# A change to a kernel

A Trainium2 kernel in Tile. Each change is traced through the code before it is run; then its result is given, and at the end why.

## The inputs

From the reference program:

~~~python
D_MODEL = 1024
BATCH = 1
SEQ = 256
DEPTH = 1
BLOCK = 128
EPS = 1e-6
MLA_HEADS = 8
MLA_NOPE = 64
MLA_ROPE = 32
MLA_V = 64
MLA_KV_RANK = 256
ROPE_THETA = 10000.0
DIL_PATTERNS = ((128, 1), (512, 4), (2048, 16))
N_DIL_GROUPS = 3
DIL_HEADS = 8
DIL_HEAD_DIM = 64
N_EXPERT_GROUPS = 4
EXPERTS_PER_GROUP = 8
N_EXPERTS = N_EXPERT_GROUPS * EXPERTS_PER_GROUP
TOP_K_EXPERT = 2
D_FF_EXPERT = 256
MLA_Q_COLS = MLA_HEADS * (MLA_NOPE + MLA_ROPE)
DIL_COLS = 3 * N_DIL_GROUPS * DIL_HEADS * DIL_HEAD_DIM
GATE_COLS = 2 * D_MODEL
IN_COLS = MLA_Q_COLS + MLA_KV_RANK + MLA_ROPE + DIL_COLS + GATE_COLS
DEPTH_2 = 2
HEAD_DIM = 128
MOBA_HEADS = 4
RET_HEADS = 4
MOBA_BLOCK = 256
MOBA_TOPK = 3
MOBA_QCHUNK = 32
RET_CHUNK = 128
CONV_WIDTH = 3
PEER_HEADS = 8
PEER_NKEYS = 128
PEER_NEXPERTS = PEER_NKEYS * PEER_NKEYS
PEER_TOPK = 16
PEER_DKEY = 256
PEER_TOKCHUNK = 128
N_EVEN = (DEPTH_2 + 1) // 2
N_ODD = DEPTH_2 // 2
MOBA_W = MOBA_HEADS * HEAD_DIM
RET_W = RET_HEADS * HEAD_DIM
def setup_inputs(seed=0):
    out = dict(first_inputs(seed))
    for name, value in second_inputs(seed + 1).items():
        if name != "x":
            out[name + "_2"] = value
    return out
def setup_inputs(seed=0):
    import zlib
    import numpy as np
    out = dict(_drawn_inputs(seed))
    spreads = {}
    factors = {'b_gate': 8.0,
     'q_norm_mla': 5.386,
     'k_norm_mla': 4.509,
     'q_norm_dil': 8.0,
     'b_router_group': 24.736,
     'b_router_expert': 3.621,
     'norm_ffn_2': 5.43,
     'final_norm_2': 8.004}
    for name, (base, spread) in spreads.items():
        noise = np.random.default_rng([zlib.crc32(name.encode()), seed]).standard_normal(out[name].shape)
        drawn = base * np.exp(spread * noise) if base else spread * noise
        out[name] = jnp.asarray(drawn.astype(out[name].dtype))
    for name, factor in factors.items():
        out[name] = (out[name] * factor).astype(out[name].dtype)
    return out
~~~

## The kernel

This version passes the check below. Parts that the changes do not touch are left out, as marked.

~~~python
import math
from contextlib import ExitStack
import numpy as np
import concourse.bass as bass
import concourse.tile as tile
from concourse import mybir
from concourse._compat import with_exitstack
F32 = mybir.dt.float32
F32R = mybir.dt.float32r
F16 = mybir.dt.float16
I32 = mybir.dt.int32
U32 = mybir.dt.uint32
# ... lines 13 to 17 left out
D = 1024
KD = 8
# ... lines 20 to 32 left out
G_OFF = {}
# ... lines 34 to 106 left out
        of, n = G_OFF[name]
# ... lines 108 to 144 left out
class Stream:
# ... lines 146 to 154 left out
        self.seq, self.end = [], {}
# ... lines 156 to 158 left out
        self.at, self.raw, self.parts = 0, [], []
        self.hook = None
        self.slots, self.cuts, self.cut, self.joins = [], [], [], {}
# ... lines 162 to 165 left out
    def more_cuts(self, phase, pool, n):
        for _ in range(n):
            tags = [f"w{c}{len(self.cuts)}" for c in "hl"]
            self.cuts.append((self.end[phase] if phase else len(self.seq),
                              lambda tags=tags: [pool.tile([128, 1024], F32R, name=t, tag=t) for t in tags]))
    def join(self, phase, n, cut):
        self.joins[n] = (self.end[phase], cut)
    def load(self, most=None):
        stop = len(self.seq) if most is None else min(len(self.raw) + most, len(self.seq))
        while len(self.raw) < stop:
# ... lines 176 to 179 left out
            slot = self.slots.pop(0)
            raw = slot[1]()
            n, j = self.seq[i]
            src = self.k.io[n][j]
            raw = raw[:, :src.shape[1]]
            self.k.nc.sync.dma_start(raw, src)
            self.raw.append((raw, slot))
    def ahead(self, n=None):
        self.load()
        while len(self.parts) < min(self.at + (n or len(self.seq)), len(self.seq)):
            if len(self.parts) in self.joins:
                self.cuts.insert(0, self.joins.pop(len(self.parts)))
            if not self.cuts:
                break
            raw, slot = self.raw[len(self.parts)]
            end, cut = self.cuts.pop(0)
            if end <= len(self.parts):
                continue
            hi, lo = (p[:, :raw.shape[1]] for p in cut())
            self.k.split_to(hi, lo, raw)
            self.parts.append((hi, lo))
            self.cut.append((end, cut))
            self.slots.append(slot)
            self.load()
    def __call__(self, n, j, ahead=True):
# ... lines 205 to 208 left out
        if i:
            self.cuts.append(self.cut[i - 1])
        if ahead:
            self.ahead()
        self.at += 1
        return self.parts[i]
class Tasks:
    def __init__(self, lanes=None):
        self.lanes, self.active, self.queue = lanes, [], []
    def add(self, g):
        self.queue.append(g)
    def step(self):
        while self.queue and (self.lanes is None or len(self.active) < self.lanes):
            self.active.append(self.queue.pop(0))
        for g in list(self.active):
            try:
                next(g)
# ... lines 226 to 230 left out
class Places:
    def __init__(self, make, names):
        self.make, self.free = make, list(names)
    def now(self):
        name = self.free.pop(0)
        return Place(name, self.make(name))
    def take(self, n=1):
        while len(self.free) < n:
            yield
        return [self.now() for _ in range(n)]
    def give(self, *places):
        self.free += [p.name for p in places]
class K:
    NEXT = {"block1": "norm_attn", "moe": "norm_ffn", "even": "mix0", "peer0": "ffn0", "odd": "mix1",
            "peer1": "ffn1", "final": None, None: None}
    def __init__(self, tc, ctx, io, out, phases, stop=None):
        self.tc, self.nc, self.io, self.out, self.stop = tc, tc.nc, io, out, stop
        self.ring = ctx.enter_context(tc.tile_pool(name="ring", bufs=1))
        self.keep = ctx.enter_context(tc.tile_pool(name="keep", bufs=1))
# ... lines 250 to 256 left out
    def split_to(self, hi, lo, x):
        self.nc.scalar.activation(hi, x, AF.Copy)
        self.nc.vector.tensor_tensor(lo, x, hi.bitcast(F32), op=OP.subtract)
    def layout(self, ring):
        self.ring_at, self.ring_n = (self.ring_at if ring == self.ring_n else 0), ring
        self.banks = Places(self.bank, [f"p{j}" for j in range(ring, 8)])
    def narrow(self):
        self.upper.close()
        self.pu = self.upper.enter_context(self.tc.tile_pool(name="pu", bufs=1, space=PSUM))
    def bank(self, name):
        pool = self.ps if name < "p4" else self.pu
        return pool.tile([128, 512], F32, name=name, tag=name, bufs=1)
    def double(self, name):
        return self.pu.tile([128, 1024], F32, name=name, tag=name, bufs=1)
    def mm(self):
        self.ring_at += 1
        return self.bank(f"p{self.ring_at % self.ring_n}")
# ... lines 274 to 288 left out
    def load_consts(self, pool, first, last, queue=None):
        a, b = C_OFF[first][0], sum(C_OFF[last])
# ... lines 291 to 295 left out
    def gain(self, name, j=0, n=1):
        o, _ = G_OFF[name]
        return self.g[:, o + j:o + j + n]
    def setup(self):
        nc, keep = self.nc, self.keep
        self.x = keep.tile([128, KD, T], F32, name="x")
# ... lines 302 to 304 left out
        for k in range(0, KD, 2):
# ... lines 306 to 317 left out
    def operands(self):
        self.xh, self.xl = (self.keep.tile([128, KD, T], F32R, name=n, tag=n) for n in ("xh", "xl"))
    def fplace(self, tag):
        return self.fp.tile([128, 1024], F32, name=tag, tag=tag)
    def front(self, pool):
# ... lines 323 to 326 left out
        self.idr = pool.tile([128, 128], F32R, name="idr")
        self.nc.scalar.activation(self.idr, self.id, AF.Copy)
        if "moe" in self.w.end:
            self.w.more("moe", [lambda j=j: pool.tile([128, 1024], F32, name=f"rawf{j}") for j in range(3)])
    def start(self, pool, ev):
        self.begin(None)
        for p in range(4):
            self.w.ahead(min(p + 1, 3))
            ev.add(self.finish(p, lambda: pool.tile([128, 2, T], F32, name="sq2", bufs=3), late=6))
            ev.step()
    def warm_up(self, pool):
        t = pool.tile([128, T], F32, name="warmx")
        self.nc.vector.memset(t, 0.0)
        b = self.bank("p0")
        for _ in range(5):
            self.nc.tensor.matmul(b[:, :T], self.ones, t, start=True, stop=True)
    def begin(self, phase):
        self.name = self.NEXT[self.following[phase]]
        self.n = self.keep.tile([128, 2, KD, T], F32R if self.name else F32, name="n", tag="P0")
# ... lines 346 to 348 left out
    def finish(self, p, sq, add=None, late=0):
        nc = self.nc
        ms = slice(2 * p, 2 * p + 2)
        if add is not None:
            for part, dst in add if isinstance(add, list) else [(add, self.x[:, ms])]:
                nc.vector.tensor_tensor(dst, part, dst, op=OP.add)
# ... lines 355 to 358 left out
        for m in range(2 * p, 2 * p + 2):
            nc.scalar.activation(self.n[:, 0, m], self.x[:, m], AF.Copy, scale=self.gain(self.name, m))
# ... lines 361 to 367 left out
        if late:
            for _ in range(late):
# ... lines 370 to 375 left out
    def out_proj(self, w, parts, phase, sq, ready=lambda half: True):
        acc = []
        for half in range(2):
            for c in range(4):
# ... lines 380 to 382 left out
                while not half and not self.banks.free:
                    self.w.hook()
                if not half:
                    acc.append(self.banks.now())
# ... lines 387 to 414 left out
    def rms(self, parity=False, eps=None):
        nc, mm = self.nc, self.nc.tensor.matmul
        self.rr = None
        b = self.banks.now()
# ... lines 419 to 426 left out
        if eps is not None:
            nc.vector.tensor_scalar(eps, ss, EPS / D, EPS * EPS, op0=OP.mult, op1=OP.add)
        self.rsqrt(self.rt, ss, D, (s[:, 2:4], s[:, 4:6]))
# ... lines 430 to 433 left out
        dst, src = r, b.t[:, T:]
        if parity:
            dst, src = dst.rearrange("p (n c) -> p n c", c=2), src.rearrange("p (c n) -> p n c", c=2)
        nc.scalar.activation(dst, src, AF.Copy)
        self.banks.give(b)
        self.rr = r
    def normed(self, pool):
        nc, name = self.nc, self.name
        old = None
        for k in range(KD + 1):
            if k < KD:
                xn = pool.tile([128, T], F32, name="xn", bufs=2)
                nc.vector.scalar_tensor_tensor(xn, self.x[:, k], self.gain(name, k), self.rr, op0=OP.mult, op1=OP.mult)
                nc.scalar.activation(self.xh[:, k], xn, AF.Copy)
# ... lines 448 to 451 left out
    def three(self, out, w, x, first, last):
        mm = self.nc.tensor.matmul
        mm(out, w[0], x[0], start=first, stop=False)
        mm(out, w[0], x[1], start=False, stop=False)
        mm(out, w[1], x[0], start=False, stop=last)
    def xpart(self, k):
        return self.xh[:, k], self.xl[:, k]
    def projT(self, out, w, xp=None, nk=KD, w0=0):
# ... lines 460 to 463 left out
    def projT2(self, outs, ws, shared):
        for k in range(0, KD, 2):
            for out, w in zip(outs, ws):
                for i in (k, k + 1):
                    s = slice(i * 128, (i + 1) * 128)
                    self.acc3(out, (w[0][:, s], w[1][:, s]), self.operand(i), i == 0, i == KD - 1, shared and out is outs[1])
# ... lines 470 to 480 left out
    def to_bank(self, dst, out, scale=None):
        for t in range(2):
            if scale is None:
                self.nc.scalar.activation(dst[:, t], out[t].t, AF.Copy)
            else:
                self.nc.scalar.activation(dst[:, t], out[t].t, AF.Copy, scale=scale[:, t:t + 1])
        self.banks.give(*out)
# ... lines 488 to 490 left out
    def causal2(self, qT, kT, v, put, dv, ready, slack=False):
        nc, mm = self.nc, self.nc.tensor.matmul
        S = yield from self.banks.take(2)
# ... lines 494 to 502 left out
        self.banks.give(*S)
        parts = ((slice(0, 128), 0), (slice(128, 384), 2))
        for c, o in parts:
            nc.vector.tensor_reduce(st[:, o:o + 2], p[:, :, c], axis=AX.X, op=OP.max)
# ... lines 507 to 520 left out
        pt = yield from self.banks.take(2)
# ... lines 522 to 528 left out
        for j in range(2):
            nc.scalar.activation(pts[:, j], pt[j].t[:, :384], AF.Copy)
        self.banks.give(*pt)
# ... lines 532 to 535 left out
        po, = yield from self.banks.take()
# ... lines 537 to 543 left out
    def dil_head(self, hp, j, qk, v, put, ready, pair):
        nc, mm = self.nc, self.nc.tensor.matmul
        r = slice(j * 64, (j + 1) * 64)
        q, k = ([qk[r, c, g * 4 + hp] for g in range(3)] for c in range(2))
        S = yield from self.banks.take(2)
# ... lines 549 to 561 left out
        self.banks.give(*S)
        nc.vector.tensor_reduce(st[:, 0:2], p, axis=AX.X, op=OP.max)
# ... lines 564 to 573 left out
        pt = yield from self.banks.take(2)
# ... lines 575 to 581 left out
        for t in range(2):
            nc.scalar.activation(pts[:, t], pt[t].t.rearrange("p (b n) -> p b n", b=4), AF.Copy)
        self.banks.give(*pt)
# ... lines 585 to 589 left out
        if not pair:
            pair += yield from self.banks.take()
# ... lines 592 to 599 left out
        pair.append(j)
        last = len(pair) == 3
        yield
        if last:
            yield from put(pair[0])
    def angles(self, pos, gains, out, pool):
# ... lines 606 to 612 left out
        n, red = (pool.tile([128, 2, 2, 16], F32, name=x) for x in ("turn", "red"))
        for i, shift in enumerate((0.25, 0.0)):
# ... lines 615 to 620 left out
        src = ang[:, None].to_broadcast([128, 2, 2, 16])
        for c in (6.28125, c2, 2 * math.pi - 6.28125 - c2):
            nc.vector.scalar_tensor_tensor(red, n, -c, src, op0=OP.mult, op1=OP.add)
            src = red
# ... lines 625 to 627 left out
        cs = pool.tile([128, 2, 2, 16], F32, name="cs")
        nc.scalar.activation(cs, red, AF.Sin)
        yield
        for q in range(2):
            g = gains[:, 32 * q:32 * q + 32].rearrange("p (j f) -> p j f", j=2)
            both = lambda a: a[:, :, None, :].to_broadcast([128, 2, 2, 16])
            nc.vector.tensor_tensor(out[:, q, 0].rearrange("p c (j f) -> p c j f", j=2), both(cs[:, 0]),
                                    g[:, None].to_broadcast([128, 2, 2, 16]), op=OP.mult)
            for j, s in ((0, -1.0), (1, 1.0)):
                nc.vector.scalar_tensor_tensor(out[:, q, 1, :, 16 * j:16 * j + 16], cs[:, 1], s,
                                               g[:, None, 1 - j].to_broadcast([128, 2, 16]), op0=OP.mult, op1=OP.mult)
    def put(self, i, dv=64, parity=False):
        def g(po):
            n = 1 if dv == 64 else 2
            src, hi, lo = po.t[:, :n * T], self.xh[:, i:i + n], self.xl[:, i:i + n]
            if parity:
                src = src.rearrange("p (c n) -> p c n", c=2)
                hi, lo = (a[:, 0].rearrange("p (n c) -> p c n", c=2) for a in (hi, lo))
            else:
                src = src.rearrange("p (j t) -> p j t", j=n)
            self.nc.scalar.activation(hi, src, AF.Copy)
            yield
            self.nc.vector.tensor_tensor(lo, src, hi.bitcast(F32), op=OP.subtract)
            self.banks.give(po)
        return g
    def grab(self, n):
        while len(self.banks.free) < n:
            self.w.hook()
        return [self.banks.now() for _ in range(n)]
    def block1(self):
        nc, tc = self.nc, self.tc
        mm = nc.tensor.matmul
        def st(j):
            return self.w("wA", j)
        with tc.tile_pool(name="b1", bufs=1) as pool:
# ... lines 663 to 689 left out
            def tokens(name, j, n, ahead=None):
                out = self.grab(2)
                for c in range(4):
                    w = self.w(name, j + c)
                    for kk in range(2):
                        k, s = 2 * c + kk, slice(kk * n, (kk + 1) * n)
                        xh, xl = self.operand(k)
                        for t, ts in enumerate(parity):
                            self.three(out[t].t[:, :n], (xh[:, ts], xl[:, ts]), (w[0][:, s], w[1][:, s]), k == 0, k == 7)
                return out
            def squares(b, h, d, eps):
# ... lines 701 to 705 left out
                nc.vector.tensor_reduce(s[:, 0], sq.rearrange("p c (h d) -> p c h d", h=h), axis=AX.X, op=OP.add)
# ... lines 707 to 720 left out
            def turned(src, n, out):
                yield
                for i in range(0, n, 4):
                    bs = yield from self.banks.take(2)
                    for j in range(4):
                        for c in range(2):
                            x = src(i + j, c)
# ... lines 728 to 732 left out
                    self.banks.give(*bs)
# ... lines 734 to 736 left out
            def latent(b):
# ... lines 738 to 754 left out
                self.banks.give(*b)
                yield
                b, = yield from self.banks.take()
# ... lines 758 to 763 left out
                for m in range(2):
                    nc.scalar.activation(in_order(ch)[:, m], bv[:, m], AF.Copy, scale=self.gain("norm_ckv", m))
# ... lines 766 to 769 left out
                self.banks.give(b)
# ... lines 771 to 773 left out
                nc.vector.tensor_reduce(kss, k2, axis=AX.X, op=OP.add)
                nc.vector.tensor_scalar(kss, kss, 1.0 / 96, EPS, op0=OP.mult, op1=OP.add)
                rotate(krot[:, :, None, :], 1, 1)
            def query(h, b):
# ... lines 778 to 784 left out
                self.banks.give(*b)
                rotate(qn[:, :, :, 64:], 0, 4)
                yield
                yield from turned(lambda i, c: qn[:, c, i], 4, lambda i, t: nc.scalar.activation(
                    in_order(qT[:96, h + i:h + i + 2]), in_order(t[:96]), AF.Copy, scale=sc[:96, 3:4]))
            def key(b):
                r = yield from squares(b, 8, 64, kss)
                for h in (0, 4):
# ... lines 793 to 799 left out
                    if h:
                        self.banks.give(*b)
                    yield
                    yield from turned(lambda i, c: kn[:, c, i], 4, lambda i, t: nc.scalar.activation(
                        in_order(kT[:96, h + i:h + i + 2]), in_order(t[:96]), AF.Copy, scale=self.gain("kg")[:96]))
# ... lines 805 to 827 left out
            def dil(u, b):
# ... lines 829 to 834 left out
                self.banks.give(*b)
                yield
                def out(i, t):
                    for j in range(2):
                        hp, n = divmod(4 * u + i + j, 6)
                        nc.scalar.activation(qk[:, n // 3, n % 3 * 4 + hp], t[:, j * T:(j + 1) * T], AF.Copy,
# ... lines 841 to 857 left out
            next(rms)
# ... lines 859 to 871 left out
            def dil_values(c, pv):
                yield from self.to_bank(vd[c], pv, self.rt)
                v_done.append(c)
# ... lines 875 to 877 left out
            def gate(m, b):
                nc.vector.tensor_tensor(gt[:, m:m + 2], b.t.rearrange("p (j t) -> p j t", j=2),
                                        self.rr[:, None, :].to_broadcast([128, 2, T]), op=OP.mult)
                self.banks.give(b)
# ... lines 882 to 889 left out
            if "moe" in self.w.end:
                self.w.more("moe", [lambda n=n: self.fplace(n) for n in EARLY])
            gv = gt.rearrange("p (a m) t -> p a m t", a=2)
            mg = pool.tile([128, 2, KD, T], F32R, name="mg", tag="qk")
            def merge(m, pa):
# ... lines 895 to 898 left out
                nc.scalar.activation(mg[:, 0, m], a[:, 0], AF.Copy)
# ... lines 900 to 910 left out
            if "moe" in self.w.end:
                xr = [self.keep.tile([128, 2, 1024], F32, name="xr", tag=n) for n in ("xh", "xl")]
                self.w.more("moe", [lambda x=x, j=j: x[:, j] for x in xr for j in range(2)])
            self.out_proj(lambda j: st(62 + j), lambda k: (mg[:, 0, k], mg[:, 1, k]), "block1",
                          lambda: scratch("sq", 512).rearrange("p (j t) -> p j t", j=2))
    def moe(self):
        nc, tc = self.nc, self.tc
        mm = nc.tensor.matmul
        wM = lambda j: self.w("wM", j, j < 190)
        with tc.tile_pool(name="moe", bufs=1) as pool:
# ... lines 921 to 927 stand in the diff
            def big():
# ... lines 929 to 937 stand in the diff
                    self.three(pl[:, :T], (w[0][:, ws], w[1][:, ws]), self.npart(k), k == 0, k == 7)
            def turn_x(c):
                for q in range(2):
                    for t in range(2):
                        pt = self.mm()
                        for j in range(4):
                            mm(pt[:, j * 128:(j + 1) * 128], self.n[:, q, 4 * c + j, t * 128:(t + 1) * 128], idr,
                               start=True, stop=True)
                        nc.scalar.activation(nT[:, q, t, c * 512:(c + 1) * 512], pt, AF.Copy)
# ... lines 947 to 957 left out
            nc.scalar.activation(sd, pr[:, 0:2], AF.Sqrt, bias=self.eps, scale=1.0 / D)
            nc.vector.tensor_scalar(v, pr[:, 0:2], 1.0 / D, EPS, op0=OP.mult, op1=OP.add)
# ... lines 960 to 972 left out
            for t in range(2):
                nc.vector.max(m8[:, t], lg[:, t, 0:8])
            for t in range(2):
                nc.vector.max_index(i8[:, t], m8[:, t], lg[:, t, 0:8])
            nc.vector.tensor_copy(gi, i8[:, :, 0])
# ... lines 978 to 983 stand in the diff
            mm(pk[:, 4:8], before, mask[:, 1], start=False, stop=True)
            mm(pk[:, 8:12], self.ones, mask[:, 0], start=True, stop=False)
            mm(pk[:, 8:12], self.ones, mask[:, 1], start=False, stop=True)
            ex = pool.tile([128, 2, 4], F32, name="ex")
            nc.vector.tensor_tensor(ex, lg[:, :, 0:4], m8[:, :, 0:1].to_broadcast([128, 2, 4]), op=OP.subtract)
            nc.scalar.activation(ex, ex, AF.Exp)
            pen = pool.tile([128, 2, 4], F32, name="pen")
            nc.vector.tensor_scalar(pen, mask, 1.0, -NEG, op0=OP.subtract, op1=OP.mult)
            mk = pool.tile([128, 2, 4], F32, name="mk")
# ... lines 993 to 998 stand in the diff
                                            op0=OP.is_equal, op1=OP.mult)
            places(0)
            el = pool.tile([128, 2, 4, 8], F32, name="el")
            for t in range(2):
# ... lines 1003 to 1010 left out
            ed = pool.tile([128, 2, 2], F32, name="ed")
            nc.vector.tensor_tensor(ed, e8[:, :, 0:2], e8[:, :, 0:1].to_broadcast([128, 2, 2]), op=OP.subtract)
            nc.scalar.activation(ed, ed, AF.Exp)
            self.preload(AF.Silu)
# ... lines 1015 to 1040 stand in the diff
            nc.vector.tensor_tensor(gs, gs, r, op=OP.mult)
            nc.vector.tensor_tensor(ed, ed, gs[:, :, None].to_broadcast([128, 2, 2]), op=OP.mult)
            comb = pool.tile([128, 2, 4, 9], F32, name="comb")
            cb = pool.tile([128, 2, 2, 32], F32, name="cb")
            for t in range(2):
# ... lines 1046 to 1053 left out
            nc.vector.tensor_reduce(cm, pk[:, 8:12], axis=AX.X, op=OP.max)
            nc.vector.tensor_scalar(over, cm, 128.5, None, op0=OP.is_gt)
            def weights(g):
                po = self.mm()
                for t in range(2):
                    mm(po[:, t * 128:(t + 1) * 128], OH[:, g, t], idr, start=True, stop=True)
                for t in range(2):
                    mm(po[:, T:T + 9], OH[:, g, t].bitcast(F32), comb[:, t, g], start=t == 0, stop=t == 1)
                ot = pool.tile([128, T], F32R, name="ot", bufs=2)
                oc = pool.tile([128, 9], F32, name="oc", bufs=2)
                nc.scalar.activation(ot, po[:, :T], AF.Copy)
                nc.scalar.activation(oc, po[:, T:T + 9], AF.Copy)
                return ot, oc
            def up(n, half, X, pg):
                for c in (0, 1) if half == 0 else (2, 3):
                    w = wM(6 * n + c)
                    for kk in range(2):
                        k = 2 * c + kk
                        ws = slice(kk * 512, kk * 512 + 512)
                        self.three(pg, (X[0][:, k], X[1][:, k]), (w[0][:, ws], w[1][:, ws]), k == 0, k == 7)
# ... lines 1074 to 1080 left out
            def turn(he):
                pt = self.mm()
                for k in range(2):
                    nc.tensor.transpose(pt[:, k * 128:(k + 1) * 128], he[:, k * 128:(k + 1) * 128], self.id)
                hh = pool.tile([128, 256], F32R, name="hh", bufs=2)
                hl = pool.tile([128, 256], F32R, name="hl", bufs=2)
                nc.scalar.activation(hh, pt[:, :256], AF.Copy)
                nc.vector.tensor_tensor(hl, pt[:, :256], hh.bitcast(F32), op=OP.subtract)
# ... lines 1089 to 1121 stand in the diff
            y, ys, wt = {}, {}, {}
            for n in range(33):
                g, e = n // 8, n % 8
                if n < 32:
                    pg = self.mm()
                    up(n, 0, X[g], pg)
                if n == 1:
# ... lines 1129 to 1134 stand in the diff
                    self.preload()
                if n == 0:
                    up(n, 1, X[g], pg)
                    pg0 = pg
                elif n < 32:
# ... lines 1140 to 1151 stand in the diff
                    sc = scatter(ys.pop(g - 1), wt[g - 1][0])
                if 2 <= e <= 5 and 8 < n < 32:
                    d = self.x[:, 2 * e - 4:2 * e - 2]
                    nc.vector.tensor_tensor(d, d, next(sc), op=OP.add)
                if n > 0:
                    q = (n - 1) // 8
                    if (n - 1) % 8 == 0:
# ... lines 1159 to 1182 stand in the diff
        sm = rx[8]()
        late = sm[:, 0:2]
        nc.vector.tensor_scalar(late, slot, 127.5, None, op0=OP.is_gt)
        CT = sm[:32, 256:512]
        for t in range(2):
# ... lines 1188 to 1198 left out
            self.split_to(w[0], w[1], raw)
            return w
        for e in range(32):
            he, parts = rx[6](), rx[7]().bitcast(F32R)
            cb = he[:, 512:768]
# ... lines 1204 to 1210 stand in the diff
                    k = 2 * c + kk
                    for m in range(4):
                        ws = slice(kk * 512 + m * 128, kk * 512 + m * 128 + 128)
                        self.acc3(pgu[m // 2][:, m % 2 * T:m % 2 * T + T], (w[0][:, ws], w[1][:, ws]),
                                  self.npart(k), k == 0, k == 7, m)
            hf = he[:, 0:512]
            hv = hf.rearrange("p (m t) -> p m t", m=2)
            nc.vector.tensor_tensor(hv, pgu[0].rearrange("p (m t) -> p m t", m=2),
# ... lines 1219 to 1221 left out
            nc.vector.tensor_tensor(hf, hf, pgu[1], op=OP.mult)
# ... lines 1223 to 1232 left out
    def acc3(self, out, w, x, first, last, m):
        mm = self.nc.tensor.matmul
        mm(out, w[0], x[0], start=first and m % 2 == 0, stop=False, skip_group_check=True)
        mm(out, w[0], x[1], start=False, stop=False, skip_group_check=True)
        mm(out, w[1], x[0], start=False, stop=last, skip_group_check=True)
    def even(self):
        nc, tc = self.nc, self.tc
        mm = nc.tensor.matmul
        def st(j):
            return self.w("wB", j)
        with tc.tile_pool(name="even", bufs=1) as pool:
# ... lines 1244 to 1250 left out
            cs = pool.tile([128, 2, T], F32, name="cs")
# ... lines 1252 to 1254 left out
            def by_r():
                while self.rr is None:
                    yield
                for j, n in enumerate(("r2cos", "r2sin")):
                    nc.vector.tensor_tensor(cs[:, j], self.cst(n), self.rr, op=OP.mult)
                done.add("cs")
            def turn(dst, j0, h, pq, scale):
                while "cs" not in done:
                    yield
                if not j0:
                    for _ in range(h):
                        yield
                tmp = pool.tile([128, 2, T], F32, name="rt", bufs=2)
                d = dst[:, h:h + 2]
                for x, a, b, j in ((d, 0, 0, 0), (tmp[:64], 64, 0, 1), (tmp[64:], 0, 64, 1)):
                    n = x.shape[0]
                    nc.vector.scalar_tensor_tensor(x, pq.t[a:a + n].rearrange("p (h t) -> p h t", h=2), scale,
                                                   cs[b:b + n, j, None, :].to_broadcast([n, 2, T]),
                                                   op0=OP.mult, op1=OP.mult)
                self.banks.give(pq)
# ... lines 1275 to 1282 left out
            def heads(dst, j0, scale):
                for h in range(0, 4, 2):
                    pq, = self.grab(1)
                    if j0 == h == 0:
                        self.projT2((pq.t[:, :T], pq.t[:, T:]), [st(0), st(1)], True)
                        rms = self.rms()
                        next(rms)
# ... lines 1290 to 1294 left out
                    ev.add(turn(dst, j0, h, pq, scale))
            def values(dst, j0, name):
                pv = self.projN(st, j0, (slice(0, 128), slice(128, 256)))
                def g():
                    yield from self.to_bank(dst, pv, self.rt)
# ... lines 1300 to 1302 left out
            def retain(h):
                pi, = yield from self.banks.take()
# ... lines 1305 to 1310 left out
                self.banks.give(pi)
# ... lines 1312 to 1314 left out
                po, = yield from self.banks.take()
# ... lines 1316 to 1321 left out
                nc.scalar.activation(ro[:, h], po.t[:, :T], AF.Copy)
                self.banks.give(po)
                yield
                if not ss:
                    ss.extend((yield from self.banks.take()))
# ... lines 1327 to 1329 left out
                ss.append(h)
                if n == 4:
                    ev.add(spread())
            def spread():
# ... lines 1334 to 1336 left out
                self.banks.give(ss[0])
                yield
                bs = yield from self.banks.take(2)
# ... lines 1340 to 1345 left out
                self.banks.give(*bs)
                done.add("ro")
            def silu(h, pg):
# ... lines 1349 to 1351 left out
                self.banks.give(pg)
# ... lines 1353 to 1360 left out
                nc.scalar.activation(hi, x, AF.Copy)
# ... lines 1362 to 1389 left out
    def odd(self):
# ... lines 1391 to 1393 left out
        with tc.tile_pool(name="odd", bufs=1) as pool:
# ... lines 1395 to 1397 left out
            def square():
# ... lines 1399 to 1401 left out
                ready.append(r2)
            ready = []
            def conv(m, pa, pb):
# ... lines 1405 to 1420 left out
                nc.scalar.activation(self.xh[:, m], t, AF.Copy)
                yield
                nc.vector.tensor_tensor(self.xl[:, m], t, self.xh[:, m].bitcast(F32), op=OP.subtract)
            for m in range(8):
                pa, pb = self.mm(), self.mm()
                if m == 0:
                    self.projT2((pb[:, :T], pa[:, :T]), [st(0), st(1)], False)
                    rms = self.rms()
                    next(rms)
# ... lines 1430 to 1438 left out
    def peer(self, l):
# ... lines 1440 to 1447 left out
        with ExitStack() as ctx:
# ... lines 1449 to 1480 left out
            def g_put(i, t0, pg):
                t = slice(t0, t0 + 8)
                pgv = pg.rearrange("p (t i) -> p i t", t=8)
                for b, o, n in parts:
# ... lines 1485 to 1488 left out
                    if m < n:
                        nc.scalar.activation(b[:, m:, t], pgv[:, o + m:o + n], AF.Copy, scale=1.0 / GSC)
            def run(units):
# ... lines 1492 to 1494 left out
                for n, (_, pe, post) in enumerate(units):
# ... lines 1496 to 1524 left out
            def v_unit(i0, n=2):
# ... lines 1526 to 1529 left out
                def pre():
                    if i0 == 120:
                        self.preload()
                    for i in range(i0, i0 + n, 2):
                        src, b = bq(i, 2), operand(i)
                        nc.scalar.activation(b[:, :, 0], src, AF.Copy)
                        nc.vector.tensor_tensor(b[:, :, 1], src, b[:, :, 0].bitcast(F32), op=OP.subtract)
# ... lines 1537 to 1542 left out
                def pe(_):
                    if not acc:
                        acc.extend(w[:, c * 512:c * 512 + 512] for w in [self.double(f"w{j}") for j in range(2)]
                                   for c in range(2))
                        acc.extend(self.mm() for _ in range(4))
                    if i0 == 64:
                        big = pool.tile([128, 8, 1024], F32R, name="cutv", tag="B0")
                        for j, at in enumerate((67, 72, 78, 85)):
                            self.w.join(f"peer{l}", self.w.end[f"peer{l}"] - 128 + at,
# ... lines 1552 to 1563 left out
                return pre, pe, lambda _: None
            with tc.tile_pool(name="route", bufs=1) as rp:
                r = self.routing(l, name, wq, rp, pool, pr, io16)
                next(r)
                parts.append((self.keep.tile([128, 16, T], F32, name="B20", tag="P0"), 64, 16))
                spare = [0.0]
                def bg():
                    spare[0] += 2.6
                    while spare[0] > 0:
                        spare[0] -= next(r, 9.9)
                run(u_unit(i, bg=bg) for i in range(0, G0, 2))
                left = sum(1 for _ in r)
            rp = ctx.enter_context(tc.tile_pool(name="peer2", bufs=1))
            self.narrow()
            parts.append((rp.tile([128, 48, T], F32, name="B3"), 80, 48))
            us = list(range(G0, 128, 2))
            per = [[] for _ in us]
            for n in range(32):
                per[1 + n * (len(us) - 2) // 32].append(n)
# ... lines 1583 to 1586 left out
            for m in range(4):
# ... lines 1588 to 1591 left out
                if m == 0:
                    self.w.ahead()
            self.drain()
            self.narrow()
    def routing(self, l, name, wq, rp, pool, pr, io16):
# ... lines 1597 to 1601 left out
        def top16(jobs, n):
            s2 = [rp.tile([128, n], F32, name=f"s2_{n}", bufs=2) for _ in jobs]
            for src, v, i in jobs:
                nc.vector.max(v[:, 0:8], src)
            for src, v, i in jobs:
                nc.vector.max_index(i[:, 0:8], v[:, 0:8], src)
            for (src, v, i), s in zip(jobs, s2):
                nc.vector.match_replace(s, v[:, 0:8], src, -3.0e38)
            for (src, v, i), s in zip(jobs, s2):
                nc.vector.max(v[:, 8:16], s)
            for (src, v, i), s in zip(jobs, s2):
# ... lines 1613 to 1620 left out
        def score(n, q):
# ... lines 1622 to 1626 left out
            if p == 1:
                nc.scalar.activation(Ss[:, h], S[h], AF.Copy)
# ... lines 1629 to 1645 left out
        for n in range(16):
            if n == 0:
                pq = self.mm()
                self.projT2((pq[:, :T], pq[:, T:]), [wq(0), wq(1)], True)
                pqs.append(pq[:, :T])
                next(rms)
                next(rms)
                continue
            if n == 1:
                pqs.append(pq[:, T:])
                continue
            pq = self.mm()
            self.projT(pq[:, :T], wq(n))
            pqs.append(pq[:, :T])
            if n == 2:
                for _ in rms:
                    pass
            else:
                score(n - 3, qs.pop(0))
            for pq in pqs:
                q = rp.tile([128, T], F32, name="q", bufs=4)
                nc.vector.tensor_tensor(q, pq, self.rr, op=OP.mult)
                qs.append(q)
            pqs = []
            next(norm, None)
            if n in (6, 8, 10, 12, 14):
                next(tg)
        score(13, qs.pop(0))
        next(tg)
        for n in (14, 15):
            score(n, qs.pop(0))
# ... lines 1677 to 1724 left out
        nc.vector.tensor_reduce(sm, gt, axis=AX.X, op=OP.add)
# ... lines 1726 to 1730 left out
        pts = [self.mm() for _ in range(2)]
        for t in range(2):
            for j, src in enumerate((sel[:, t, 0], sel[:, t, 1], gk[:, t])):
                nc.tensor.transpose(pts[t][:, j * 128:(j + 1) * 128], src.rearrange("p k h -> p (k h)"), self.id)
        yield 2.7
        for t in range(2):
            src = [pts[t][:, j * 128:(j + 1) * 128].rearrange("p (n e) -> p n e", e=8) for j in range(3)]
            ii, gg = (pr[n][:, 16 * t:16 * t + 16] for n in ("ii", "gg"))
            nc.vector.tensor_copy(ii[:, :, 0], src[0])
            nc.vector.tensor_copy(ii[:, :, 1], src[1])
            nc.vector.tensor_scalar(gg[:, :, 0], src[2], GSC, None, op0=OP.mult)
            nc.vector.scalar_tensor_tensor(gg[:, :, 1], src[2], GSC, gg[:, :, 0], op0=OP.mult, op1=OP.subtract)
    def final(self):
        nc, tc = self.nc, self.tc
        with tc.tile_pool(name="fin", bufs=1) as pool:
            self.layout(4)
            b = self.mm()
            for m in range(KD):
                for t in range(2):
                    nc.tensor.matmul(b[:, t * KD + m:t * KD + m + 1], self.n[:, 1, m, t * 128:(t + 1) * 128], self.ones1,
                                     start=True, stop=True)
            s = pool.tile([128, 4, 2], F32, name="s")
            nc.vector.tensor_reduce(s[:, 3], b[:, :2 * KD].rearrange("p (t m) -> p t m", t=2), axis=AX.X, op=OP.add)
            self.rsqrt(s[:, 0], s[:, 3], D, (s[:, 1], s[:, 2]))
            for m in range(KD):
                nc.scalar.activation(self.n[:, 0, m], self.x[:, m], AF.Copy, scale=self.gain("final", m))
# ... lines 1757 to 1759 left out
            for k in range(0, KD, 2):
# ... lines 1761 to 1764 left out
def body(ctx, tc, io, out, phases=("block1", "moe", "even", "peer0", "odd", "peer1", "final"), stop=None):
# ... lines 1766 to 1769 left out
    with ExitStack() as front:
        if {"block1", "moe"} & set(phases):
            k.fp = front.enter_context(tc.tile_pool(name="front", bufs=1))
        if phases[0] != "block1":
# ... lines 1774 to 1778 left out
            if phases[0] == "moe":
                k.front(k.fp)
        for p in phases:
            if p in ("block1", "moe"):
                getattr(k, p)()
    for p in phases:
        if p.startswith("peer"):
            k.peer(int(p[4]))
        elif p not in ("block1", "moe"):
# ... lines 1788 to 1790 left out
def kernel(**inputs):
# ... lines 1792 to 1795 left out
    io = {n: nc.dram_tensor(f"in_{n}", a.shape, mybir.dt.from_np(a.dtype), kind="ExternalInput").ap()
          for n, a in arrays.items()}
    out = nc.dram_tensor("out_0_dram", (D, T), F32, kind="ExternalOutput").ap()
# ... lines 1799 to 1802 left out
~~~

## The check

Each version is built for the chip and then run in the instruction-level simulator with its race detector on. The run must end, and the outputs must be finite and agree with the reference within bounds. A version can fail by a data race, a semaphore race, a deadlock, NaN or inf, wrong values, a read of memory that it has not written, or a refusal by the build. The simulator fills memory that was never written with NaN and refuses most reads of bytes that still belong to an earlier tile. Tile gives a tile its slot at its first write; tiles of one tag take their slots in the order in which the code first writes them, while other ready work may be reordered; a deadlock over slots is found when the kernel is built. The race detector takes semaphore waits and drains, with what follows from them, as order. Queue order serves between TensorE's matmuls and transposes, except in the row-tile case below; on another engine it does not order a compute instruction's write after an earlier compute instruction's read, whatever the distance. It also counts as data races, when nothing orders them, two engines on one PSUM bank and 32-partition quadrant, reads included; two matmuls from different row tiles of one tiling mode into one bank and quadrant; and two Pool instructions in which different Q7 cores both read or both write the same 16 partitions, the cores being counted from each operand's start partition. A wait on an engine's compute instruction covers its earlier compute instructions. Most reads of SBUF or PSUM bytes last written under another tensor's name are refused, padding included.

## Change 1, to the kernel above

~~~diff
--- before.py
+++ after.py
@@ -921,7 +921,10 @@
             before, iota = self.cst("before"), self.cst("iota")
             self.w.more("moe", [lambda: pool.tile([128, 1024], F32, name="rawm")])
             rx = [lambda n=n: self.fplace(n) for n in EARLY]
-            self.w.more_cuts("moe", pool, 1)
+            end = self.w.end["moe"]
+            self.w.join("moe", end - 190, lambda: [pool.tile([128, 1024], F32R, name=f"w{c}m") for c in "hl"])
+            self.w.join("moe", end - 121, lambda: [w[:, j] for w in [
+                pool.tile([128, 2, 1024], F32R, name="cutm", tag="nT")] for j in range(2)])
             self.layout(4)
             self.tasks(None)
             turns = [0]
@@ -929,9 +932,13 @@
                 turns[0] += 1
                 return [self.bank(f"p{4 + 2 * (turns[0] % 2) + c}") for c in range(2)]
             idr = self.idr
+            def fill(n):
+                b = self.mm()
+                for _ in range(n):
+                    mm(b, idr, self.n[:, 0, 0:2].rearrange("p k t -> p (k t)"), start=True, stop=True)
             w = self.w("wR", 0, False)
             pl, pr, ptl = self.bank("p4"), self.bank("p5"), self.bank("p6")
-            nT = pool.tile([128, 2, 2, D], F32R, name="nT")
+            nT = pool.tile([128, 2, 2, D], F32R, name="nT", tag="nT")
             def score(ks):
                 for k in ks:
                     ws = slice(k * 128, k * 128 + 128)
@@ -978,6 +985,7 @@
             mask = pool.tile([128, 2, 4], F32, name="mask")
             nc.vector.tensor_tensor(mask, iota[:, None, 0:4].to_broadcast([128, 2, 4]),
                                     gi[:, :, None].to_broadcast([128, 2, 4]), op=OP.is_equal)
+            fill(3)
             pk = self.bank("p7")
             mm(pk[:, 0:4], before, mask[:, 0], start=True, stop=True)
             mm(pk[:, 4:8], self.ones, mask[:, 0], start=True, stop=False)
@@ -993,6 +1001,7 @@
             nc.vector.tensor_tensor(mk, mask, pk[:, 0:8].rearrange("p (t g) -> p t g", t=2), op=OP.mult)
             nc.vector.tensor_reduce(slot, mk, axis=AX.X, op=OP.add)
             OH = pool.tile([128, 4, 2, 128], F32R, name="OH")
+            fill(3)
             def places(g):
                 for t in range(2):
                     nc.vector.tensor_scalar(OH[:, g, t], iota, slot[:, t:t + 1], mask[:, t, g:g + 1],
@@ -1015,26 +1024,39 @@
             xf = pool.tile([128, 2, 2], F32, name="xf")
             nc.vector.tensor_copy(xf, x8[:, :, 0:2])
             nc.vector.tensor_reduce(gs, ex, axis=AX.X, op=OP.add)
-            def gather(g):
-                X = [pool.tile([128, KD, 128], F32R, name=n, bufs=2) for n in ("Xh", "Xl")]
+            def gather():
+                X[0] = [pool.tile([128, KD, 128], F32R, name=n) for n in ("Xh", "Xl")]
                 for q in range(2):
                     for c in range(2):
                         px = self.mm()
                         for j in range(4):
                             k = 4 * c + j
                             for t in range(2):
-                                mm(px[:, j * 128:(j + 1) * 128], nT[:, q, t, k * 128:(k + 1) * 128], OH[:, g, t],
+                                mm(px[:, j * 128:(j + 1) * 128], nT[:, q, t, k * 128:(k + 1) * 128], OH[:, 0, t],
                                    start=t == 0, stop=t == 1)
-                        dst, src = X[q][:, 4 * c:4 * c + 4], px.rearrange("p (k s) -> p k s", k=4)
+                        dst, src = X[0][q][:, 4 * c:4 * c + 4], px.rearrange("p (k s) -> p k s", k=4)
                         if (c + q) % 2 == 0:
                             nc.scalar.activation(dst, src, AF.Copy)
                         else:
                             nc.vector.tensor_copy(dst, src)
-                        yield X
+            def gather3():
+                X3 = [pool.tile([128, KD, 3, 128], F32R, name=n) for n in ("X3h", "X3l")]
+                for g in range(1, 4):
+                    X[g] = [x[:, :, g - 1] for x in X3]
+                for q in range(2):
+                    for k in range(KD):
+                        px = self.mm()[:, :384]
+                        for t in range(2):
+                            mm(px, nT[:, q, t, k * 128:(k + 1) * 128], OH[:, 1:4, t], start=t == 0, stop=t == 1)
+                        dst, src = X3[q][:, k], px.rearrange("p (g s) -> p g s", g=3)
+                        if k % 2 == 0:
+                            nc.scalar.activation(dst, src, AF.Copy)
+                        else:
+                            nc.vector.tensor_copy(dst, src)
+                        yield
             self.w.ahead()
             X = {}
-            for X[0] in gather(0):
-                pass
+            gather()
             nc.vector.tensor_reduce(es, ed, axis=AX.X, op=OP.add)
             nc.vector.tensor_tensor(gs, gs, es, op=OP.mult)
             nc.vector.reciprocal(gs, gs)
@@ -1089,33 +1111,24 @@
                 return hh, hl
             def down(n, h, y):
                 ws = [wM(6 * n + 4)]
-                if n == 31:
-                    self.w.ahead(2)
                 for k, c in ((0, 0), (1, 0), (0, 1), (1, 1)) if n == 31 else ((0, 0), (0, 1), (1, 0), (1, 1)):
                     if k == len(ws):
                         ws.append(wM(6 * n + 5))
                     ks, cs = slice(k * 128, k * 128 + 128), slice(c * 512, c * 512 + 512)
                     self.three(y[c], (h[0][:, ks], h[1][:, ks]), (ws[k][0][:, cs], ws[k][1][:, cs]),
                                n % 8 == 0 and k == 0, n % 8 == 7 and k == 1)
-            def spread_out(y, last):
+            def spread_out(y):
                 ys = []
                 for c in range(2):
-                    if last:
-                        ys.append(pool.tile([128, 512], F32, name="ys", tag=f"yh{c}"))
-                        nc.scalar.activation(ys[c], y[c], AF.Copy)
-                        continue
                     ys += [pool.tile([128, 512], F32R, name=f"{n}{c}") for n in ("yh", "yl")]
                     nc.scalar.activation(ys[-2], y[c], AF.Copy)
                     nc.vector.tensor_tensor(ys[-1], y[c], ys[-2].bitcast(F32), op=OP.subtract)
                 return ys
-            def scatter(ys, ot, last=False):
+            def scatter(ys, ot):
                 for m in range(0, 8, 2):
                     pm = self.mm()
                     for j in range(2):
                         out, cs = pm[:, j * T:(j + 1) * T], slice((m + j) % 4 * 128, (m + j) % 4 * 128 + 128)
-                        if last:
-                            mm(out, ys[m // 4][:, cs], ot.bitcast(F32), start=True, stop=True)
-                            continue
                         for q in range(2):
                             mm(out, ys[m // 4 * 2 + q][:, cs], ot, start=q == 0, stop=q == 1)
                     yield pm.rearrange("p (j t) -> p j t", j=2)
@@ -1129,6 +1142,8 @@
                     wt[0] = weights(0)
                     he = act(0, wt[0][1], pg0)
                     up(n, 1, X[g], pg)
+                if 0 < n < 8:
+                    next(xs)
                 if n > 0:
                     ht = turn(he)
                 if n == 32:
@@ -1140,12 +1155,12 @@
                     if n > 1:
                         up(n, 1, X[g], pg)
                     he = act(n, wt[g][1], pg)
-                if e == 0 and g < 3:
-                    places(g + 1)
-                if e == 1 and g < 3:
-                    xs = gather(g + 1)
-                if 1 <= e <= 4 and g < 3:
-                    X[g + 1] = next(xs)
+                if n == 0:
+                    for h in range(1, 4):
+                        places(h)
+                    xs = gather3()
+                for _ in range(1 + (n > 5) if 0 < n < 8 else 0):
+                    next(xs)
                 if e == 6 and g < 3:
                     wt[g + 1] = weights(g + 1)
                 if e == 2 and n > 8:
@@ -1159,24 +1174,26 @@
                         y[q] = big()
                     down(n - 1, ht, y[q])
                     if (n - 1) % 8 == 7:
-                        ys[q] = spread_out(y.pop(q), q == 3)
+                        if q < 3:
+                            ys[q] = spread_out(y.pop(q))
             flag = nc.values_load(over[0:1, 0:1], min_val=0, max_val=1)
             with tc.If(flag > 0):
                 self.moe_rest(rx, comb, slot, pool)
                 self.preload()
             self.operands()
-            def spare():
-                return pool.tile([128, KD, 128], F32R, name="Xh", bufs=2)[:, 0:4].bitcast(F32) \
+            ys = spread_out(y.pop(3))
+            def spare(turn=[0]):
+                turn[0] += 1
+                return pool.tile([128, KD, 128], F32R, name=("Xh", "Xl")[turn[0] % 2])[:, 0:4].bitcast(F32) \
                     .rearrange("p (j k) s -> p j (k s)", j=2)
             self.begin("moe")
-            for m, pm in enumerate(scatter(ys.pop(3), wt[3][0], True)):
+            for m, pm in enumerate(scatter(ys, wt[3][0])):
                 self.ev.add(self.finish(m, spare, pm))
-                if m == 1:
-                    self.w.ahead(2)
                 self.w.hook()
             self.drain()
     def moe_rest(self, rx, comb, slot, pool):
         nc = self.nc
+        self.banks.free = ["p6", "p7"]
         self.operand = self.npart
         for _ in self.rms():
             pass
@@ -1204,7 +1221,7 @@
             pc = self.mm()
             nc.tensor.matmul(pc[:, :T], self.id[:32, e:e + 1].to_broadcast([32, 128]), CT, start=True, stop=True)
             nc.scalar.activation(cb, pc[:, :T], AF.Copy)
-            pgu = [self.bank(f"p{4 + 2 * (e % 2) + c}") for c in range(2)]
+            pgu = [self.bank(f"p{6 + c}") for c in range(2)]
             for c in range(4):
                 w = load(6 * e + c)
                 for kk in range(2):
~~~

### Trace

1. The diff, hunk by hunk.
   - Cuts: one `more_cuts` pair is replaced by two joins, at `end - 190` (tiles `whm`, `wlm`) and at `end - 121` (tile `cutm`, tag `nT`).
   - `fill`: dummy matmuls from `idr` and `self.n` into ring banks p0-p3. `nT` gains an explicit tag.
   - Two `fill(3)` calls, around `pk` (p7) and `OH`.
   - `gather` handles group 0 only, with single-buffered `Xh`/`Xl`. `gather3` writes `X3h`/`X3l` for groups 1-3.
   - `down` loses `self.w.ahead(2)`. `spread_out` and `scatter` lose their `last` form.
   - The loop reschedules `next(xs)` and `places`.
   - The last group's `spread_out` moves behind the `If`. `spare` alternates `Xh`/`Xl`, and one `ahead(2)` goes.
   - Beside the ring banks, `moe_rest` is limited to banks p6 and p7.

2. Joins. `join` stores `self.joins[n] = (self.end[phase], cut)`, and `ahead` inserts the entry when `len(self.parts)` equals the key. The last wM use is 6*31+5 = 191, so wM has 192 pieces; `end - 190` is piece 2 and `end - 121` is piece 71. If cutting has already passed piece 2, the key never matches and one cut pair is simply missing; the loop still recycles through `self.cuts.append(self.cut[i - 1])`. The printed lines do not give the ring's number of cuts.

3. Does `cutm` ask for the slot of `nT` before the readers of `nT` are written in the code? `nT` is read in `gather` and `gather3` only. With N live cuts, part 71 is cut when the stream is at about 71-N. The last `next(xs)` is at n=7, after pieces up to about 45 have been used. N would have to exceed about 24 pairs of 8 KiB, 192 KiB, which does not fit beside the other tiles. So `nT` has its last reader earlier in code than the first write of `cutm`, and Tile makes that write wait on TensorE's reads. Both sizes fit: `nT` is 2*2*1024*4 = 16 KiB and `cutm` is 8 KiB. On recycling, the lambda makes a new `cutm` tile, whose write waits for the previous one's readers.

4. Is what is read from a cut always written under its own name? `split_to` writes `hi` and `lo` over `raw.shape[1]` columns, and the parts returned are those same slices. No padding is read.

5. Removed `ahead` in `down(31)`. `wM(190)` and `wM(191)` run with `ahead` False, so both parts must already exist. At call i the cut of i-1 is returned and `ahead` fills up to i+N parts. At the last call before 190, 192 parts exist when N is 3 or more; `start` already calls `ahead(min(p + 1, 3))`, and moe adds cuts. In n=31 the order (0,0),(1,0),(0,1),(1,1) reads `ws[0]` after `wM(191)` has put its cut back in the list. No `ahead` runs before those reads in the code, so nothing re-cuts it early. The other removed `ahead(2)`, at m=1, was prefetch: the next phase's call runs `ahead` itself. Lines 205-208 are left out.

6. `fill`. The operands are F32R `idr` and F32R `self.n[:, 0, 0:2]`, flattened to 512 columns, into one whole bank of 2 KiB. Each matmul has `start=True, stop=True`; nothing reads the bank, as in `warm_up`. Its ring tile is followed by other ring tiles, ordered by Tile on the same TensorE queue. `pk` is on p7, outside the ring.

7. `gather3` count. The generator yields 2*8 = 16 times. n=1..5: one `next` before `turn` and one afterwards, 2*5 = 10. n=6,7: 1+2 each, 6. Total 16, so no `StopIteration`, and all 16 copies are in the code by n=7. `X[1]` is first used at n=8 by `up(8, 0, X[g], pg)`, whose read therefore follows all writes. `places(1..3)` runs at n=0, before the first `next(xs)` at n=1, so `OH[:, 1:4]` is written.

8. Operands of `gather3`. The moving side `OH[:, 1:4, t]` is [128,3,128] with steps 256 and 1: 384 elements, under the 512-column limit. The output is `[:, :384]`, 1536 bytes of one bank. `start` at t=0 and `stop` at t=1 make one group per bank. The copy's view `p (g s) -> p g s` is [128,3,128] and matches `X3[q][:, k]`. The view `x[:, :, g - 1]` gives [128,8,128], and `[:, k]` is 128 contiguous columns as stationary. A matmul with a 3-D moving side and a flat output agrees in count; the Trainium skill does not say that a builder refuses it.

9. Ring depth: can a held `pg` be overtaken? The ring has four banks, so three other `mm()` calls may lie between `pg` and its last read. At n=1: `pg`, then `weights(0)`, `next(xs)`, `turn`, then `act(1)`: exactly three others. `pg0` meets `pg` and `weights` before `act(0)`: two. For n=2..7: `next(xs)` and `turn`, two, before `act`; the further `next(xs)` calls follow `act`. No fourth call precedes the read, so no slot cycle forms. The lines of `act` are left out, but its call is unaltered.

10. Banks over the `If`. `big` toggles: y[0] p6/p7, y[1] p4/p5, y[2] p6/p7, y[3] p4/p5. y[3] now stays live across the `If`. `moe_rest` sets `self.banks.free = ["p6", "p7"]`, so `rms` takes p6, and `pgu` uses `p{6 + c}`, p6 and p7; `self.mm` uses p0-p3. y[2] was spread out at n=24. The old `p4 + 2 * (e % 2) + c` would have met y[3]; the new line keeps clear of it. `pgu` is single-buffered now: the next expert's matmuls wait on the VectorE readers by Tile's release, which come earlier in code.

11. Afterwards `banks.free` holds only p6 and p7 in Python. Does a later phase need four? `layout` rebuilds the list, and the scatter and `finish` lines shown use ring banks. The `layout` call of `even` would stand in left-out lines 1244-1250, so this is open but not a shown fault.

12. Last scatter. `ys` has four F32R tiles `yh0, yl0, yh1, yl1`; index `m // 4 * 2 + q` reaches 3. `wt[3][0]` is F32R `ot`. The earlier `ys` of q=2 was consumed by the four `next(sc)` at e=2..5 of g=3. hi plus lo with a one-hot `ot` keeps the precision of groups 0-2.

13. `spare`. Before, two buffers of `Xh`; now one `Xh` and one `Xl` in turn: Xl, Xh, Xl. Reuse distance stays two. `X[0]` is last used at n=7. The shape `[:, 0:4]` to [128,2,256] is unchanged. Whether left-out lines 1188-1198 use those tags cannot be seen.

14. Space. `Xh`/`Xl` go from 16 to 8 KiB, `X3` adds 24 KiB, and the cut pair replaces a pair: 16 KiB growth per partition. The total cannot be formed from the printed lines. This is the main uncertainty for the build.

15. Weighing. No shown line leaves a read unwritten, a bank shared or a count wrong. The riskiest new access is y[3] on p4/p5 held across the `If`, closed by `self.banks.free = ["p6", "p7"]` and the p6/p7 `pgu`; next is `cutm` over `nT`, closed by the 16 `next(xs)` ending at n=7. What remains is space. The forecast is a pass.

Verdict before the run: it passes the check (chance of passing: 77 in 100).

### Result

The version passed the check. It also gave the right result on a Trainium2 chip.

## Why change 1 passed

A near version deadlocked:

~~~text
DeadlockException: Deadlock detected!
Tile p4_6082 (needed by I-6081, BassTileConditionalBlock from kernel.py::1180) is waiting for a slot of tag 'p4' (without tag= or offset=, a tile's tag is its name) of pool 'pu' (bufs=1); all of that tag's slots are held by p4_5539.
If the tiles on a line above must be live at the same time, raise bufs= for their tag or give some of them another tag.
  line 1815, in kernel: with tile.TileContext(nc) as tc:
~~~

From that version to this one:

~~~diff
--- before.py
+++ after.py
@@ -1194,4 +1194,5 @@
     def moe_rest(self, rx, comb, slot, pool):
         nc = self.nc
+        self.banks.free = ["p6", "p7"]
         self.operand = self.npart
         for _ in self.rms():
~~~

The weak place is y[3], which stays live across the conditional. `big` toggles with `4 + 2 * (turns[0] % 2) + c`, so y[0] to y[3] get p6/p7, p4/p5, p6/p7, p4/p5. `ys = spread_out(y.pop(3))` now stands after `with tc.If(flag > 0):`, so p4 and p5 are released only by code behind that block.

Inside the block, `rms` does `b = self.banks.now()`, which pops the first free name. `layout(4)` lists p4 to p7, and the near version leaves that list alone. Its message says that p4_6082, needed by the BassTileConditionalBlock, waits for tag 'p4' with bufs=1, held by p4_5539. The holder is likely y[3][0] and the claimant likely the bank of `rms`. The conditional is scheduled as one unit, and under this kernel's `tc.manual_schedule` the release stays behind it, so neither can go first.

The only differing line, `self.banks.free = ["p6", "p7"]`, sends `rms` to p6. y[2] left p6/p7 at n=24, and `self.bank(f"p{6 + c}")` keeps the experts there too. The rule comes from the message and the code: where `tc.manual_schedule` fixes the order of the engines, a one-slot tag cannot be claimed inside a block while its holder's last reader stands after that block.

The trace in hindsight. The forecast was right, and step 10 decided it: it traced y[3] to p4/p5 and closed the risk with the line that the near run shows to be necessary.

Step 3's "exceed about 24 pairs" is too low. By step 5's own count, call i leaves i+N parts; piece 71 needs 72 parts, so with i=43, the call of `wM(45)`, N must be at least 29, or 232 KiB. Its conclusion stands. The other counts recompute: 16 `next(xs)`, three ring calls at n=1, index 3 in `ys`, 16 KiB growth.

Step 5's N of 3 or more leaned on `start` and left-out lines. Steps 9, 11 and 13 also left unseen lines open. The pass settles space, the bank list in later phases and, for this build, the cut supply.

To carry over. When a PSUM tile's last read is moved behind a conditional block, list every bank that the block claims, including those popped from a free list by helpers such as `rms`, and check that none is the held one.
